# FFN pipeline rescheduling: VectorE weight sums for the seven-product pairs, split SiLU tiles, and moved residual, right-sum and gate-up operand steps

A Trainium2 kernel in raw Bass, reviewed for correctness before it was run.

## The reference

~~~python
import jax, jax.numpy as jnp
from jax import lax
import numpy as np
D_MODEL = 2048
BATCH = 1
SEQ = 256
DEPTH = 1
D_FF = 5632
CONV_WIDTH = 1024
CONV_K = 3
N_HEADS = 16
N_KV = 4
GROUP = N_HEADS // N_KV
HEAD_DIM = 64
ATTN_WIDTH = N_HEADS * HEAD_DIM
MIX_WIDTH = CONV_WIDTH + ATTN_WIDTH
KV_WIDTH = N_KV * HEAD_DIM
CMP_BLOCK = 32
CMP_STRIDE = 16
CMP_HIDDEN = 256
SLC_BLOCK = 64
SLC_TOPK = 16
N_LOCAL = 2
WINDOW = 512
Q_BLOCK = 128
N_GATES = 3
ROPE_THETA = 10000.0
EPS = 1e-6
NEG = -1e30
FORCE = 1e9
IN_WIDTH = 3 * CONV_WIDTH + ATTN_WIDTH + 6 * KV_WIDTH + N_GATES * N_HEADS
kernel_name = "hybrid_conv_nsa_macaron"
def rmsnorm(x, g):
    xf = x.astype(jnp.float32)
    y = xf * lax.rsqrt(jnp.mean(xf * xf, axis=-1, keepdims=True) + EPS)
    return (y * g.astype(jnp.float32)).astype(x.dtype)
def swiglu(h, wg, wu, wd):
    return (jax.nn.silu(h @ wg) * (h @ wu)) @ wd
def rope_tables(s):
    pos = jnp.arange(s, dtype=jnp.float32)
    inv = ROPE_THETA ** (-jnp.arange(0, HEAD_DIM, 2, dtype=jnp.float32) / HEAD_DIM)
    ang = pos[:, None] * inv[None, :]
    return jnp.cos(ang), jnp.sin(ang)
def apply_rope(x, cos, sin):
    x1, x2 = jnp.split(x, 2, axis=-1)
    c = cos[None, :, None, :]
    s = sin[None, :, None, :]
    return jnp.concatenate([x1 * c - x2 * s, x2 * c + x1 * s], axis=-1).astype(x.dtype)
def masked_softmax(s, mask):
    s = jnp.where(mask, s.astype(jnp.float32), NEG)
    return jax.nn.softmax(s, axis=-1) * mask
def short_conv_mixer(h, b_gate, c_gate, conv_w):
    u = c_gate * h
    y = lax.conv_general_dilated(
        u, conv_w[:, None, :].astype(u.dtype), window_strides=(1,),
        padding=[(CONV_K - 1, 0)], dimension_numbers=("NWC", "WIO", "NWC"),
        feature_group_count=CONV_WIDTH)
    return b_gate * y
def compress(tok, w1, w2, pe):
    s = tok.shape[1]
    n_cmp = (s - CMP_BLOCK) // CMP_STRIDE + 1
    idx = jnp.arange(n_cmp)[:, None] * CMP_STRIDE + jnp.arange(CMP_BLOCK)[None, :]
    blocks = tok[:, idx] + pe[None, None, :, None, :]
    hid = jax.nn.gelu(jnp.einsum('bnlhd,ldf->bnhf', blocks, w1))
    return jnp.einsum('bnhf,fd->bnhd', hid, w2)
def nsa_attention(q, kc, vc, ks, vs, kw, vw, gates):
    bsz, s = q.shape[0], q.shape[1]
    n_cmp = kc.shape[1]
    n_slc = s // SLC_BLOCK
    top_k = min(SLC_TOPK, n_slc)
    n_qb = s // Q_BLOCK
    q = (q * (HEAD_DIM ** -0.5)).reshape(bsz, s, N_KV, GROUP, HEAD_DIM)
    gates = gates.reshape(bsz, s, N_KV, GROUP, N_GATES)
    cmp_start = jnp.arange(n_cmp) * CMP_STRIDE
    cmp_end = cmp_start + CMP_BLOCK - 1
    slc_start = jnp.arange(n_slc) * SLC_BLOCK
    overlap = jnp.clip(jnp.minimum(cmp_start[:, None] + CMP_BLOCK, slc_start[None, :] + SLC_BLOCK)
                       - jnp.maximum(cmp_start[:, None], slc_start[None, :]), 0, None)
    overlap = overlap.astype(jnp.float32) / CMP_BLOCK
    ks_blk = ks.reshape(bsz, n_slc, SLC_BLOCK, N_KV, HEAD_DIM).transpose(0, 3, 1, 2, 4)
    vs_blk = vs.reshape(bsz, n_slc, SLC_BLOCK, N_KV, HEAD_DIM).transpose(0, 3, 1, 2, 4)
    kw_pad = jnp.pad(kw, ((0, 0), (WINDOW, 0), (0, 0), (0, 0)))
    vw_pad = jnp.pad(vw, ((0, 0), (WINDOW, 0), (0, 0), (0, 0)))
    bi = jnp.arange(bsz)[:, None, None, None]
    hi = jnp.arange(N_KV)[None, None, :, None]
    jblk = jnp.arange(n_slc)
    def block(c):
        s0 = c * Q_BLOCK
        qc = lax.dynamic_slice_in_dim(q, s0, Q_BLOCK, axis=1)
        gc = lax.dynamic_slice_in_dim(gates, s0, Q_BLOCK, axis=1)
        t = s0 + jnp.arange(Q_BLOCK)
        sc = jnp.einsum('bqhgd,bnhd->bqhgn', qc, kc)
        mc = (cmp_end[None, :] <= t[:, None])[None, :, None, None, :]
        pc = masked_softmax(sc, mc)
        o_cmp = jnp.einsum('bqhgn,bnhd->bqhgd', pc.astype(vc.dtype), vc)
        imp = jnp.einsum('bqhgn,nj->bqhj', pc, overlap)
        tb = t // SLC_BLOCK
        forced = (jblk[None, :] == 0) | ((jblk[None, :] <= tb[:, None])
                                         & (jblk[None, :] > tb[:, None] - N_LOCAL))
        valid = slc_start[None, :] <= t[:, None]
        imp = jnp.where(forced[None, :, None, :], FORCE, imp)
        imp = jnp.where(valid[None, :, None, :], imp, NEG)
        top_val, top_idx = lax.top_k(imp, top_k)
        sel_ok = top_val > 0.5 * NEG
        k_sel = ks_blk[bi, hi, top_idx]
        v_sel = vs_blk[bi, hi, top_idx]
        k_sel = k_sel.reshape(bsz, Q_BLOCK, N_KV, top_k * SLC_BLOCK, HEAD_DIM)
        v_sel = v_sel.reshape(bsz, Q_BLOCK, N_KV, top_k * SLC_BLOCK, HEAD_DIM)
        pos = top_idx[..., None] * SLC_BLOCK + jnp.arange(SLC_BLOCK)
        ms = sel_ok[..., None] & (pos <= t[None, :, None, None, None])
        ms = ms.reshape(bsz, Q_BLOCK, N_KV, 1, top_k * SLC_BLOCK)
        ss = jnp.einsum('bqhgd,bqhmd->bqhgm', qc, k_sel)
        ps = masked_softmax(ss, ms)
        o_slc = jnp.einsum('bqhgm,bqhmd->bqhgd', ps.astype(v_sel.dtype), v_sel)
        kwc = lax.dynamic_slice_in_dim(kw_pad, s0, Q_BLOCK + WINDOW, axis=1)
        vwc = lax.dynamic_slice_in_dim(vw_pad, s0, Q_BLOCK + WINDOW, axis=1)
        p = s0 - WINDOW + jnp.arange(Q_BLOCK + WINDOW)
        dist = t[:, None] - p[None, :]
        mw = ((dist >= 0) & (dist < WINDOW) & (p >= 0)[None, :])[None, :, None, None, :]
        sw = jnp.einsum('bqhgd,bkhd->bqhgk', qc, kwc)
        pw = masked_softmax(sw, mw)
        o_win = jnp.einsum('bqhgk,bkhd->bqhgd', pw.astype(vwc.dtype), vwc)
        o = gc[..., 0:1] * o_cmp + gc[..., 1:2] * o_slc + gc[..., 2:3] * o_win
        return o.reshape(bsz, Q_BLOCK, ATTN_WIDTH)
    out = lax.map(block, jnp.arange(n_qb))
    return out.transpose(1, 0, 2, 3).reshape(bsz, s, ATTN_WIDTH)
def hybrid_mixer(h, w_in, conv_w, cmp_k_w1, cmp_k_w2, cmp_k_pe, cmp_v_w1, cmp_v_w2,
                 cmp_v_pe, conv_out_norm, attn_out_norm, w_out, cos, sin):
    bsz, s, _ = h.shape
    proj = h @ w_in
    sizes = [CONV_WIDTH, CONV_WIDTH, CONV_WIDTH, ATTN_WIDTH] + [KV_WIDTH] * 6
    cuts = list(np.cumsum(sizes))
    (c_h, c_b, c_c, q, k_c, v_c, k_s, v_s, k_w, v_w, g) = jnp.split(proj, cuts, axis=-1)
    y_conv = short_conv_mixer(c_h, c_b, c_c, conv_w)
    hd = lambda a, n: a.reshape(bsz, s, n, HEAD_DIM)
    q = apply_rope(hd(q, N_HEADS), cos, sin)
    k_c = apply_rope(hd(k_c, N_KV), cos, sin)
    k_s = apply_rope(hd(k_s, N_KV), cos, sin)
    k_w = apply_rope(hd(k_w, N_KV), cos, sin)
    kc = compress(k_c, cmp_k_w1, cmp_k_w2, cmp_k_pe)
    vc = compress(hd(v_c, N_KV), cmp_v_w1, cmp_v_w2, cmp_v_pe)
    gates = jax.nn.sigmoid(g).reshape(bsz, s, N_HEADS, N_GATES)
    y_attn = nsa_attention(q, kc, vc, k_s, hd(v_s, N_KV), k_w, hd(v_w, N_KV), gates)
    y = jnp.concatenate([rmsnorm(y_conv, conv_out_norm), rmsnorm(y_attn, attn_out_norm)], axis=-1)
    return y @ w_out
def setup_inputs(seed: int = 0) -> dict:
    key = jax.random.key(seed)
    ks = jax.random.split(key, 24)
    f32 = jnp.float32
    nrm = lambda k, shape, scale: (jax.random.normal(k, shape, f32) * scale)
    gain = lambda k, n: 1.0 + 0.02 * jax.random.normal(k, (DEPTH, n), f32)
    L = DEPTH
    return {
        "x": jax.random.normal(ks[0], (BATCH, SEQ, D_MODEL), f32),
        "ffn1_norm": gain(ks[1], D_MODEL),
        "ffn1_wg": nrm(ks[2], (L, D_MODEL, D_FF), D_MODEL ** -0.5),
        "ffn1_wu": nrm(ks[3], (L, D_MODEL, D_FF), D_MODEL ** -0.5),
        "ffn1_wd": nrm(ks[4], (L, D_FF, D_MODEL), D_FF ** -0.5),
        "mix_norm": gain(ks[5], D_MODEL),
        "w_in": nrm(ks[6], (L, D_MODEL, IN_WIDTH), D_MODEL ** -0.5),
        "conv_w": nrm(ks[7], (L, CONV_K, CONV_WIDTH), CONV_K ** -0.5),
        "cmp_k_w1": nrm(ks[8], (L, CMP_BLOCK, HEAD_DIM, CMP_HIDDEN), (CMP_BLOCK * HEAD_DIM) ** -0.5),
        "cmp_k_w2": nrm(ks[9], (L, CMP_HIDDEN, HEAD_DIM), CMP_HIDDEN ** -0.5),
        "cmp_k_pe": nrm(ks[10], (L, CMP_BLOCK, HEAD_DIM), 0.1),
        "cmp_v_w1": nrm(ks[11], (L, CMP_BLOCK, HEAD_DIM, CMP_HIDDEN), (CMP_BLOCK * HEAD_DIM) ** -0.5),
        "cmp_v_w2": nrm(ks[12], (L, CMP_HIDDEN, HEAD_DIM), CMP_HIDDEN ** -0.5),
        "cmp_v_pe": nrm(ks[13], (L, CMP_BLOCK, HEAD_DIM), 0.1),
        "conv_out_norm": gain(ks[14], CONV_WIDTH),
        "attn_out_norm": gain(ks[15], ATTN_WIDTH),
        "w_out": nrm(ks[16], (L, MIX_WIDTH, D_MODEL), MIX_WIDTH ** -0.5),
        "ffn2_norm": gain(ks[17], D_MODEL),
        "ffn2_wg": nrm(ks[18], (L, D_MODEL, D_FF), D_MODEL ** -0.5),
        "ffn2_wu": nrm(ks[19], (L, D_MODEL, D_FF), D_MODEL ** -0.5),
        "ffn2_wd": nrm(ks[20], (L, D_FF, D_MODEL), D_FF ** -0.5),
        "final_norm": 1.0 + 0.02 * jax.random.normal(ks[21], (D_MODEL,), f32),
    }
def reference(x, ffn1_norm, ffn1_wg, ffn1_wu, ffn1_wd, mix_norm, w_in, conv_w,
              cmp_k_w1, cmp_k_w2, cmp_k_pe, cmp_v_w1, cmp_v_w2, cmp_v_pe,
              conv_out_norm, attn_out_norm, w_out, ffn2_norm, ffn2_wg, ffn2_wu,
              ffn2_wd, final_norm):
    cos, sin = rope_tables(x.shape[1])
    for i in range(DEPTH):
        x = x + 0.5 * swiglu(rmsnorm(x, ffn1_norm[i]), ffn1_wg[i], ffn1_wu[i], ffn1_wd[i])
        x = x + hybrid_mixer(rmsnorm(x, mix_norm[i]), w_in[i], conv_w[i],
                             cmp_k_w1[i], cmp_k_w2[i], cmp_k_pe[i],
                             cmp_v_w1[i], cmp_v_w2[i], cmp_v_pe[i],
                             conv_out_norm[i], attn_out_norm[i], w_out[i], cos, sin)
        x = x + 0.5 * swiglu(rmsnorm(x, ffn2_norm[i]), ffn2_wg[i], ffn2_wu[i], ffn2_wd[i])
    return rmsnorm(x, final_norm)
_drawn_inputs = setup_inputs
def setup_inputs(seed=0):
    import zlib
    import numpy as np
    out = dict(_drawn_inputs(seed))
    spreads = {}
    factors = {'ffn1_norm': 5.03,
     'cmp_k_pe': 5.458,
     'conv_out_norm': 5.827,
     'attn_out_norm': 5.85,
     'ffn2_norm': 8.0,
     'final_norm': 2.747}
    for name, (base, spread) in spreads.items():
        noise = np.random.default_rng([zlib.crc32(name.encode()), seed]).standard_normal(out[name].shape)
        drawn = base * np.exp(spread * noise) if base else spread * noise
        out[name] = __import__('jax').numpy.asarray(drawn.astype(out[name].dtype))
    for name, factor in factors.items():
        out[name] = (out[name] * factor).astype(out[name].dtype)
    return out
~~~

## The kernel before

This version passed the check below.

Parts that the change does not touch are left out, as marked.

~~~python
import concourse.bass as bass
from concourse import mybir
from contextlib import ExitStack
F32 = mybir.dt.float32
F32R = mybir.dt.float32r
BF16 = mybir.dt.bfloat16
ALU = mybir.AluOpType
ACT = mybir.ActivationFunctionType
AX = mybir.AxisListType
P = 128
TOK = 256
NT = TOK // P
DM = 2048
FF = 5632
CH = 512
KD = DM // P
KF = FF // P
NFC = FF // CH
NDC = DM // CH
GK = 2
SLOTS = 4
CONV = 1024
CT = CONV // P
HEADS, KV, GRP, HD = 16, 4, 4, 64
CMP_BLOCK, CMP_STRIDE, CMP_HID = 32, 16, 256
NCMP = (TOK - CMP_BLOCK) // CMP_STRIDE + 1
NCP = 16
SQ = 32
QB = P // SQ
EPS = 1e-6
BIG = 1e30
JD = KD // GK
JF = KF // GK
JH = CT // GK
FFN_GROUPS = 2 * NFC * JD + NDC * JF
PART0 = [0, 6]
PARTN = [6, 5]
CHUNK_SLOTS = 2 * JD
QUADS = [4, 3]
GATE, UP, PAIR, PAIR2 = range(4)
FIRST = [(GATE, 0), (GATE, 1), (UP, 0), (UP, 1), (GATE, 4), (GATE, 5), (UP, 4), (UP, 5),
         (PAIR, 2), (PAIR2, 2), (GATE, 6), (GATE, 7), (PAIR, 3), (PAIR2, 3), (UP, 6), (UP, 7)]
CHUNK = [(GATE, 0), (GATE, 1), (GATE, 4), (GATE, 5), (GATE, 6), (PAIR, 2), (PAIR2, 2), (GATE, 7),
         (UP, 0), (UP, 1), (PAIR, 3), (PAIR2, 3), (UP, 4), (UP, 5), (UP, 6), (UP, 7)]
CHUNK3 = [(GATE, 0), (GATE, 4), (GATE, 5), (GATE, 6), (PAIR, 1), (PAIR2, 1), (GATE, 7), (UP, 0),
          (PAIR, 2), (PAIR2, 2), (UP, 4), (UP, 5), (PAIR, 3), (PAIR2, 3), (UP, 6), (UP, 7)]
THREE = (5, 6, 10)
LATE = (0,) + THREE
H_QUAD = {1: 0, 2: 1, 3: 2}
PAIRS = 2
def chunk_table(n):
    return FIRST if n == 0 else CHUNK3 if n in THREE else CHUNK
def chunk_pairs(n):
    return [p for p, (kind, _) in enumerate(chunk_table(n)) if kind == PAIR]
LEFT, RIGHT = GATE, UP
HALF0 = [(LEFT, 0), (LEFT, 2), (LEFT, 4), (LEFT, 6), (LEFT, 8), (PAIR, 1), (PAIR2, 1), (LEFT, 9),
         (RIGHT, 0), (RIGHT, 2), (PAIR, 3), (PAIR2, 3), (RIGHT, 4), (RIGHT, 6), (PAIR, 5), (PAIR2, 5),
         (RIGHT, 8), (LEFT, 10), (LEFT, 11), (RIGHT, 9), (PAIR, 7), (PAIR2, 7), (RIGHT, 10), (RIGHT, 11)]
DOWN = [[HALF0, HALF0],
        [[(LEFT, 0), (LEFT, 2), (LEFT, 4), (LEFT, 6), (LEFT, 7), (PAIR, 1), (PAIR2, 1), (RIGHT, 0),
          (RIGHT, 2), (RIGHT, 4), (PAIR, 3), (PAIR2, 3), (LEFT, 8), (LEFT, 9), (PAIR, 5), (PAIR2, 5),
          (RIGHT, 6), (RIGHT, 7), (RIGHT, 8), (RIGHT, 9)],
         [(LEFT, 0), (LEFT, 2), (LEFT, 4), (LEFT, 5), (LEFT, 6), (LEFT, 7), (LEFT, 8), (LEFT, 9),
          (PAIR, 1), (PAIR2, 1), (RIGHT, 0), (RIGHT, 2), (PAIR, 3), (PAIR2, 3)]
         + [(RIGHT, q) for q in (4, 5, 6, 7, 8, 9)]]]
HALF = [len(DOWN[part][0]) for part in range(2)]
def down_job(part):
    return [(h, p, kind, q) for h in range(NDC // 2) for p, (kind, q) in enumerate(DOWN[part][h])]
def chunk_slot(n):
    return CHUNK_SLOTS * n + (len(down_job(0)) if n >= PART0[1] else 0)
def down_slot(part, h=0):
    return chunk_slot(PART0[part] + PARTN[part] - 1) + CHUNK_SLOTS + h * HALF[part]
def left_end(part, h):
    return max(p for p, (kind, _) in enumerate(DOWN[part][h]) if kind in (LEFT, PAIR2)) + 1
def last_pair(part, h):
    return max(p for p, (kind, _) in enumerate(DOWN[part][h]) if kind == PAIR)
def left_steps(part):
    table = {}
    for h in range(NDC // 2):
        for k in range(5):
            at = h * HALF[part] + left_end(part, h) + 2 + k
            table.setdefault(min(at, 2 * HALF[1] - 1) if part else at, []).append((h, k))
    return table
def pairs():
    slots, jobs = [], []
    for part in range(2):
        for n in range(PART0[part], PART0[part] + PARTN[part]):
            slots += [chunk_slot(n) + p for p in chunk_pairs(n)]
            jobs.append(n)
        for h in range(NDC // 2):
            slots += [down_slot(part, h) + p for p, (kind, _) in enumerate(DOWN[part][h]) if kind == PAIR]
            jobs.append(("down", part, h))
    return slots, jobs
PAIR_SLOTS, PAIR_JOBS = pairs()
def pair_no(f, c):
    return f * len(PAIR_SLOTS) + PAIR_SLOTS.index(c - FFN0[f])
def job_no(f, key):
    return f * len(PAIR_JOBS) + PAIR_JOBS.index(key)
def quad_no(f, n):
    part = int(n >= PART0[1])
    q = n - PART0[part]
    return f * sum(QUADS) + part * QUADS[0] + q if q < QUADS[part] else None
R_FFN1B, R_CONV, R_ATT, R_FFN2B = range(4)
def resid(stage, n):
    return NT * (stage * NDC + n + 1)
MIX0 = FFN_GROUPS
N_IN = 11
IN_COL = [4096, 3072, 3584, 4608, 5120, 2560, 512, 2048, 0, 1536, 1024]
KC, Q0, Q1, KS, KW, CC_UP, CH_UP, CC_LO, CH_LO, CB_UP, CB_LO = range(N_IN)
GU_AT = 3
X0_AT = 22
TURN_STEPS = [0, 1, 2, 3, 7]
def mixer_order():
    order = [(("in", jb), j) for jb in range(KS) for j in range(JD)]
    k_slots = [(("in", jb), j) for jb in (KS, KW) for j in range(JD)]
    order += k_slots[:1]
    for j in range(JD):
        order += [(("cmp",), j)] + k_slots[3 * j // 2 + 1:3 * (j + 1) // 2 + 1]
    order += k_slots[3 * JD // 2 + 1:]
    order += [(("in", jb), j) for jb in range(KW + 1, N_IN) for j in range(JD)]
    for half in range(2):
        order += [(("out", n), 2 * half + j) for n in ((1, 0) if half == 0 else (0, 1)) for j in range(JH // 2)]
    order += [(("out", n), j) for n in range(2, 2 * NDC) for j in range(JH)]
    return order
MIX_ORDER = mixer_order()
AT = {key: MIX0 + n for n, key in enumerate(MIX_ORDER)}
FFN0 = [0, MIX0 + len(MIX_ORDER)]
END = FFN0[1] + FFN_GROUPS
OUT0 = AT[("out", 1), 0]
WARM = [7, 6]
TICK0 = AT[("in", CH_UP), 4]
UNITS = NT * KV
PARK_AT = [AT[("in", Q0), 0] + 2 * n for n in range(2 * NDC)]
BACK_AT = [OUT0 - 1 + n for n in range(2 * NDC)]
def started(jb):
    return AT[("in", jb), 0]
def done(*job):
    return max(c for (jb, _), c in AT.items() if jb == job) + 1
def projections(jb):
    return NT * (jb if jb > CH_LO else jb + 1)
GATE_COL = 5632
NG = 3 * HEADS
CONV_K_ORDER = [2, 3, 0, 1]
V_FFN1, V_MIX, V_FFN2, V_CONVW, V_GC, V_GA, V_PEK, V_PEV, NVEC = 0, 16, 32, 48, 72, 80, 88, 104, 120
C_ID, C_CAUSAL, C_CMASK, C_BMASK, C_VALID, C_COS, C_SIN, C_ONE = 0, 128, 256, 288, 292, 294, 422, 550
NCONST = 551
RS_FFN1, RS_MIX, RS_CONV, RS_ATT, RS_FFN2, RS_FINAL = range(6)
TICKS = GRP * (UNITS - 1) + 10
# ... lines 149 to 160 left out
def mixer_banks():
# ... lines 162 to 168 left out
    for m in range(TICKS):
        if output_at(m) is not None:
            uses.append((("O", output_at(m)), 5))
        if fill_at(m) is not None:
            uses.append((("PT",) + fill_at(m), 4))
        if m < NT * HEADS:
# ... lines 175 to 178 left out
    first = {4: 2 * NDC, 5: 2 * NDC, 6: 0, 7: 0}
    seen, table = dict(first), {}
    for key, bank in uses:
        table[key] = (bank, seen[bank])
        seen[bank] += 1
    return table, extra, seen
def count(c, i=None, per=0):
    return c if i is None else i * per + c
def build_program(nc, a, out):
    USE, EXTRA, seen = mixer_banks()
    X_USE = {4: (0, NDC, seen[4]), 5: (0, NDC, seen[5])}
# ... lines 190 to 201 left out
    x_parked = nc.dram_tensor("x_parked", (NT, P, DM), F32, kind="Internal").ap().rearrange("t p d -> p t d")
# ... lines 203 to 336 left out
    with ctx:
        ps = ctx.enter_context(nc.psum_tensor("ps", [P, 8, CH], F32))
        sem = lambda n: ctx.enter_context(nc.semaphore(n))
# ... lines 340 to 464 left out
        def _(sp):
# ... lines 466 to 481 left out
            def ffn(f):
                c0 = FFN0[f]
                for p, (kind, q) in enumerate(FIRST):
                    if f == 0 and p % 2 == 0 and p < 2 * NDC:
                        load_x(p // 2)
                    if f == 0 and p == 0:
                        sp.dma_start(raw[:, 0, 1, :], wg[0][:, 1, 0:CH]).then_inc(landed[0], 16)
                    else:
                        w = wg[f] if kind in (GATE, PAIR) else wu[f]
                        load(c0 + p, w[:, GK * q:GK * q + GK, 0:CH])
                for part in range(2):
# ... lines 493 to 495 left out
                    for n in range(first, first + chunks):
                        for p, (kind, q) in enumerate(chunk_table(n)):
                            w = wg[f] if kind in (GATE, PAIR) else wu[f]
                            load(c0 + chunk_slot(n) + p, w[:, GK * q:GK * q + GK, n * CH:n * CH + CH])
                    c = c0 + down_slot(part)
# ... lines 501 to 602 left out
        def _(pe):
            mm = nc.tensor.matmul
            def group(c, i, per, hi, lo, k, banks, first, last, tiles=range(NT), signal=group_done, opened=(), skip=False):
                pe.wait_ge(lo_ready, count(c + 1, i, per))
                s = c % SLOTS
                for kk in range(GK):
                    for t, bank in enumerate(banks):
                        if t not in tiles:
                            continue
                        o = ps[:, bank, :]
                        x_hi = hi[:, k + kk, t * P:t * P + P]
                        x_lo = lo[:, k + kk, t * P:t * P + P]
                        begin = first and kk == 0 and t not in opened
                        mm(o, x_hi, w_hi[:, s, kk, :], start=begin, stop=False, skip_group_check=skip)
                        mm(o, x_hi, w_lo[:, s, kk, :], start=False, stop=False, skip_group_check=skip)
                        ins = mm(o, x_lo, w_hi[:, s, kk, :], start=False, stop=last and kk == GK - 1,
                                 skip_group_check=skip)
                if signal is not None:
                    ins.then_inc(signal, 1)
            def seven_products(f, c, hi, lo, k, s_hi, s_lo, job, first, last, i=None, opens=None, hold=None):
# ... lines 623 to 639 left out
                product(PROD5, sm(1), d(T1), first, last)
                if hold is not None:
                    hold()
                product(PROD7, sm(3), d(T3), first, last)
# ... lines 644 to 721 left out
            def ffn(f):
# ... lines 723 to 730 left out
                ready = set()
                for p, (kind, q) in enumerate(FIRST):
                    if kind in (GATE, UP) and q not in ready:
                        x_operand(which, q)
                        ready.add(q)
                    if f == 1 and p == 2:
                        pe.wait_ge(resid_done, resid(R_ATT, NDC - 1))
                    if p == chunk_pairs(0)[0]:
                        pe.wait_ge(hs_lo_ready, f + 1)
                        for b in range(2):
                            pe.wait_ge(free[4 + b], operand_use(which, b, NDC - 1) + 1)
                            if f == 1:
                                pe.wait_ge(free[6 + b], seen[6 + b])
                    if kind == PAIR:
                        first = p == chunk_pairs(0)[0]
                        seven_products(f, c + p, hT_hi, hT_lo, GK * q, hs_hi[:, H_QUAD[q], :, :],
                                       hs_lo[:, H_QUAD[q], :, :], job_no(f, 0), first, not first, opens=False,
                                       hold=(lambda: pe.wait_ge(vecs_ready, 2)) if f == 0 and first else None)
                    elif kind in (GATE, UP) and (f or p):
                        group(c + p, None, 0, hT_hi, hT_lo, GK * q, [2 * kind, 2 * kind + 1], q == 0,
                              p == len(FIRST) - 1, skip=True)
                    if f == 0 and p in (2, 4):
                        x_transposes(0, p // 2 + 1)
# ... lines 754 to 757 left out
                def chunk(n, i=None):
# ... lines 759 to 763 left out
                    at_ = chunk_pairs(n)
                    for p, (kind, q) in enumerate(chunk_table(n)):
                        if p == at_[0]:
                            if n == PART0[1]:
                                pe.wait_ge(right_read, NT * (2 * f + 2))
                            else:
                                pe.wait_ge(gu_done, count(2 * (NFC * f + n), i, 2))
                        if kind == PAIR:
                            h = H_QUAD[q]
                            seven_products(f, c + p, hT_hi, hT_lo, GK * q, hs_hi[:, h, :, :], hs_lo[:, h, :, :],
                                           job_no(f, n), p == at_[0], p == at_[-1], i)
                        elif kind in (GATE, UP):
                            group(c + p, i, CHUNK_SLOTS, hT_hi, hT_lo, GK * q, [2 * kind, 2 * kind + 1], q == 0,
                                  kind == UP and p == len(CHUNK) - 1, opened=(0,) if kind == UP else (), skip=True)
                def down(part):
                    c = FFN0[f] + down_slot(part)
                    chunks_done = NFC * f + PART0[part] + PARTN[part]
                    at_ = [[p for p, (kind, _) in enumerate(table) if kind == PAIR] for table in DOWN[part]]
                    order = down_job(part)
                    late = [g for g, (_, _, _, q) in enumerate(order) if q >= 2 * PARTN[part] - 2][0]
                    pe.wait_ge(silu_done, 2 * chunks_done)
                    pe.wait_ge(gu_lo, chunks_done - 1)
                    for g, (h, p, kind, q) in enumerate(order):
                        if g == late:
                            pe.wait_ge(gu_lo, chunks_done)
# ... lines 789 to 800 left out
                        if f == part == h == 1 and p >= HALF[part] - SLOTS:
                            continue
                        if kind == PAIR:
                            seven_products(f, c + g, guT_hi, guT_lo, GK * q, gs_hi[:, q // 2, :, :],
                                           gs_lo[:, q // 2, :, :], job_no(f, ("down", part, h)), p == at_[h][0],
                                           p == at_[h][-1])
                        elif kind in (LEFT, RIGHT):
                            group(c + g, None, 0, guT_hi, guT_lo, GK * q, [2 * kind, 2 * kind + 1], q == 0,
                                  kind == RIGHT and p == HALF[part] - 1, opened=(0,) if kind == RIGHT else (),
                                  skip=True)
                        if f == 0 and part == 1 and g in (X0_AT, len(order) - 1):
                            x_transposes(1, int(g > X0_AT))
                    if f == part == 1:
                        tail = [(c + g, job_[3]) for g, job_ in enumerate(order)][-SLOTS:]
                        for t in range(NT):
                            for c1, q in tail:
                                ends = c1 == END - 1
                                signal = group_done if t == NT - 1 else first_tile_done if ends else None
                                group(c1, None, 0, guT_hi, guT_lo, GK * q, [2, 3], False, ends, tiles=[t],
                                      signal=signal, skip=True)
                chunk(1)
# ... lines 822 to 839 left out
            def kvd_transposes(n):
                bank, u = USE["kvd", n]
                if n == 0:
                    pe.wait_ge(prod_free, len(PAIR_JOBS))
                pe.wait_ge(kvd_ready, NT)
                to_bank(bank, u)
# ... lines 846 to 922 left out
            def tick(m):
                if output_at(m) is not None:
                    weighted_values(output_at(m))
                if fill_at(m) is not None:
                    prob_transposes(*fill_at(m))
                if m < NT * HEADS:
# ... lines 929 to 1073 left out
        def _(act):
# ... lines 1075 to 1131 left out
            def hi_pair2(c, i=None):
# ... lines 1133 to 1135 left out
                act.activation(w_hi[:, s, 1, :], raw[:, s, 1, :], ACT.Copy).then_inc(hi_ready, 1)
            def slot(f, c, kind, i=None):
                if kind == PAIR2:
                    hi_pair2(c, i)
                    wt_high(f, c - 1, 1, i)
                else:
                    hi(c, i, CHUNK_SLOTS)
                    if kind == PAIR:
                        wt_high(f, c, 0, i)
            def product1_copy(f, key, last, i=None):
# ... lines 1146 to 1150 left out
            def hs_high(f):
                act.wait_ge(hs_ready, f + 1)
                act.activation(hs_hi[:, :, :, :], hs[:, :, :, :], ACT.Copy).then_inc(hs_hi_ready, 1)
            def silu(f, n, i=None, tiles=range(NT)):
                if n == 0:
                    act.wait_ge(rs_done, (RS_FFN2 if f else RS_FFN1) + 1)
                else:
                    act.wait_ge(gu_squares, count(NFC * f + n, i, 1))
                for t in tiles:
                    act.wait_ge(gate_added, count(2 * (NFC * f + n) + t + 1, i, 2))
                    act.activation(gu[:, t, :], ps[:, t, :], ACT.Silu,
                                   scale=rs[:, RS_FFN2 if f else RS_FFN1, t:t + 1]).then_inc(silu_done, 1)
            def late_silu(f, n, t):
                if t == 0:
                    product1_copy(f, n, FFN0[f] + chunk_slot(n) + chunk_pairs(n)[-1])
                silu(f, n, tiles=(t,))
            def gu_operand(f, n, i=None):
                act.wait_ge(gu_moved, count(16 * QB * QB * (NFC * f + n + 1), i, 16 * QB * QB))
# ... lines 1169 to 1174 left out
            def gs_high(n, quad, i=None):
                q = n - PART0[int(n >= PART0[1])]
                if quad is not None:
                    act.wait_ge(gs_ready, count(quad + 1, i, 1))
                    dst, src = [buf[:, q, :, :] if i is None else buf[:, bass.ds(i + q, 1), :, :].rearrange(
                        "p q s t -> p (q s) t") for buf in (gs_hi, gs)]
                    act.activation(dst, src, ACT.Copy).then_inc(gs_hi_ready, 1)
            def ffn(f):
                c = FFN0[f]
                phase = RS_FFN2 if f else RS_FFN1
                if f == 0:
                    def x_ready(n):
                        act.wait_ge(x_landed[n], 16)
                        if n == 0:
                            act.wait_ge(x_half_landed, 16)
                            act.wait_ge(warm_done, 2)
                    sq = [lambda n=n: square(RS_FFN1, n, lambda: x_ready(n)) for n in range(NDC)]
                    op = [lambda n=n: x_operand(0, n) for n in range(NDC)]
                    first_operands()
                    x_operand(0, 0, 1)
                    after = {1: [sq[0]], 2: [op[1]], 3: [sq[1]], 4: [op[2], lambda: hs_high(0)],
                             5: [sq[2]], 6: [op[3], sq[3]], 7: [lambda: root(RS_FFN1)], 10: [vectors]}
                else:
                    after = {2: [lambda: x_square(RS_FFN2, NDC - 1, resid(R_ATT, NDC - 1))], 3: [lambda: hs_high(1)],
                             5: [lambda: x_operand(2, NDC - 1)], 6: [lambda: root(RS_FFN2)]}
                for p, (kind, _) in enumerate(FIRST):
                    if f or p:
                        slot(f, c + p, kind)
                    for g in after.get(p, ()):
                        g()
                def chunk(n, i=None):
                    c = FFN0[f] + chunk_slot(n)
                    gu_at = 10 if n in THREE else 12
                    for p, (kind, _) in enumerate(chunk_table(n)):
                        slot(f, c + p, kind, i)
                        if n - 1 in LATE and n != PART0[1] and p < NT:
                            late_silu(f, n - 1, p)
                        if n != PART0[1]:
                            if p == gu_at:
                                gu_operand(f, n - 1, i)
                            if p == gu_at + 1:
                                gs_high(n - 1, quad_no(f, n - 1), i)
                        if n == PART0[1] and p == 0:
                            product1_copy(f, ("down", 0, 1), c - HALF[0] + last_pair(0, 1))
                        if p == 14 and n not in LATE:
                            product1_copy(f, n, c + chunk_pairs(n)[-1], i)
                        if p == 15 and n not in LATE:
                            silu(f, n, i)
                def down(part):
                    c = FFN0[f] + down_slot(part)
                    n_last = PART0[part] + PARTN[part] - 1
                    copies = {h * HALF[part] + left_end(part, h) + 2: h for h in range(NDC // 2)}
                    for g, (h, p, kind, _) in enumerate(down_job(part)):
                        slot(f, c + g, kind)
                        if n_last in LATE and g < NT:
                            late_silu(f, n_last, g)
                        if g == (12 if part == 0 else 10):
                            gu_operand(f, n_last)
                        if g in copies:
                            h1 = copies[g]
                            product1_copy(f, ("down", part, h1), c + h1 * HALF[part] + last_pair(part, h1))
                        if part == 1:
                            for n, g1 in enumerate((23, 25, 39)):
                                if g == g1 and (f or n < 2):
                                    x_square(RS_FINAL if f else RS_MIX, n, resid(R_FFN2B if f else R_FFN1B, n))
                            if f == 0 and g == X0_AT + 4:
                                x_operand(1, 0)
                chunk(1)
                with act.Fori(0, QUADS[0] - 1) as i:
                    chunk(2, i)
                for n in range(QUADS[0] + 1, PARTN[0]):
                    chunk(n)
                down(0)
                chunk(PART0[1])
                chunk(PART0[1] + 1)
                with act.Fori(0, QUADS[1] - 1) as i:
                    chunk(PART0[1] + 2, i)
# ... lines 1252 to 1419 left out
            def mixer():
# ... lines 1421 to 1432 left out
                for m in range(TICKS):
                    if output_at(m) is not None:
                        put(TICK0 + 3 + m, lambda u=output_at(m): shift_halves(u))
                for jb in range(N_IN):
# ... lines 1437 to 1476 left out
                for m in range(TICKS):
                    if fill_at(m) is not None:
                        put(TICK0 + 2 + m, lambda m=m: prob_high(*fill_at(m)))
                for n in range(NDC - 1):
# ... lines 1481 to 1516 left out
        def _(dve):
# ... lines 1518 to 1543 left out
            OP_X = {0: 0, 1: 2 * NDC, 2: 2 * (2 * NDC)}
# ... lines 1545 to 1559 left out
                if cols > 1:
                    seq(nc.vector.tensor_reduce(var[:, phase, :], ssq[:, phase, :, 0:cols], axis=AX.X, op=ALU.add))
                    src = var[:, phase, :]
                else:
                    src = ssq[:, phase, :, 0]
                nc.vector.tensor_scalar(var[:, phase, :], src, 1.0 / width, EPS, ALU.mult,
                                        ALU.add).then_inc(var_done, 1)
            def inverse_root(phase):
                dve.wait_ge(root_done, phase + 1)
                nc.vector.reciprocal(rs[:, phase, :], var[:, phase, :]).then_inc(rs_done, 1)
                dve.wait_ge(rs_done, phase + 1)
            def weight_sums(f, c, i=None):
                s, no = c % SLOTS, pair_no(f, c)
                for u in range(2):
                    dve.wait_ge(landed[s + u], landed_value(c + u, i, CHUNK_SLOTS))
                if no:
                    dve.wait_ge(pair_done, count(no, i, PAIRS))
                w = raw[:, s:s + 2, :, :].rearrange("p u k n -> p (u k) n")
                tt(wt[:, T1:T3 + 1, :], w[:, 2, :].unsqueeze(1).to_broadcast([P, 2, CH]), w[:, 0::3, :],
                   ALU.subtract).then_inc(t1_ready, 1)
                dve.wait_ge(t1_ready, count(no + 1, i, PAIRS))
                tt(wt[:, T2, :], w[:, 3, :], wt[:, T1, :], ALU.subtract).then_inc(t2_ready, 1)
                dve.wait_ge(t2_ready, count(no + 1, i, PAIRS))
                tt(wt[:, T4, :], w[:, 1, :], wt[:, T2, :], ALU.subtract).then_inc(t_ready, 1)
            def wt_low(f, c, half, i=None):
                dve.wait_ge(t_hi_ready, count(2 * pair_no(f, c) + half + 1, i, 2 * PAIRS))
                sl = slice(2 * half, 2 * half + 2)
                tt(wt_lo[:, sl, :], wt[:, sl, :], wt_hi[:, sl, :].bitcast(F32),
                   ALU.subtract).then_inc(t_lo_ready, 1)
            def slot(f, c, kind, next_kind, i=None):
                if kind == PAIR2:
                    s = c % SLOTS
                    dve.wait_ge(hi_ready, count(c + 1, i, CHUNK_SLOTS))
                    tt(w_lo[:, s, 1, :], raw[:, s, 1, :], w_hi[:, s, 1, :].bitcast(F32),
                       ALU.subtract).then_inc(lo_ready, 1)
                    wt_low(f, c - 1, 1, i)
                else:
                    lo(c, i, CHUNK_SLOTS)
                    if kind == PAIR:
                        wt_low(f, c, 0, i)
                if next_kind == PAIR:
                    weight_sums(f, c + 1, i)
            def h_sums(f):
                for b in range(2):
                    dve.wait_ge(free[4 + b], operand_use(2 if f else 0, b, 1) + 1)
                pick = lambda buf: buf[:, 2:8, :].rearrange("p (q r) t -> p q r t", q=3)
                h = h_sum[:, :, :].rearrange("p q (r t) -> p q r t", r=2)
                tt(h, pick(hT_hi).bitcast(F32), pick(hT_lo).bitcast(F32), ALU.add).then_inc(hs_full, 1)
                dve.wait_ge(hs_full, f + 1)
                block_ = lambda t, kk: h[:, :, kk, t * P:t * P + P]
                o = lambda n: hs[:, :, n - 1, :]
                tt(o(1), block_(1, 0), block_(1, 1), ALU.add).then_inc(hs1_ready, 1)
                tt(o(3), block_(1, 0), block_(0, 0), ALU.subtract)
                dve.wait_ge(hs1_ready, f + 1)
                tt(o(2), o(1), block_(0, 0), ALU.subtract).then_inc(hs2_ready, 1)
                dve.wait_ge(hs2_ready, f + 1)
                tt(o(4), block_(0, 1), o(2), ALU.subtract).then_inc(hs_ready, 1)
            def hs_low(f):
                dve.wait_ge(hs_hi_ready, f + 1)
                tt(hs_lo[:, :, :, :], hs[:, :, :, :], hs_hi[:, :, :, :].bitcast(F32),
                   ALU.subtract).then_inc(hs_lo_ready, 1)
            def product_sums(f, key, i=None):
                no = count(job_no(f, key) + 1, i, 1)
                tt(z[:, 0, :], ps[:, PROD6, :], z[:, 0, :], ALU.add).then_inc(prod_d, 1)
                dve.wait_ge(prod_d, no)
                tt(z[:, 1, :], ps[:, PROD7, :], z[:, 0, :], ALU.add).then_inc(prod_e, 1)
                dve.wait_ge(prod_e, no)
            def right_sums(f, key, i=None):
                no = count(job_no(f, key) + 1, i, 1)
                tt(z[:, 0, :], ps[:, PROD5, :], z[:, 0, :], ALU.add).then_inc(prod_f, 1)
                dve.wait_ge(prod_f, no)
# ... lines 1631 to 1693 left out
            def gu_sums(f, n, quad, i=None):
                if quad is not None:
                    dve.wait_ge(gu_moved, count(16 * QB * QB * (NFC * f + n + 1), i, 16 * QB * QB))
                    _, buf, _ = gs_parts(n, i)
# ... lines 1698 to 1705 left out
            def gu_operand(f, n, quad, i=None):
# ... lines 1707 to 1710 left out
                ins = tt(split(guT_lo[:, sl, :]), gu_raw[:, :, :, :].rearrange("p t a (k s) -> p k (t a) s", s=SQ),
                         split(guT_hi[:, sl, :].bitcast(F32)), ALU.subtract)
                if quad is not None:
                    dve.wait_ge(gs_hi_ready, count(quad + 1, i, 1))
                    low, buf, high = gs_parts(n, i)
# ... lines 1716 to 1723 left out
            def residual(n, done, pair, scale):
                dve.wait_ge(group_done, done)
                for t in range(NT):
                    xs = x[:, t, n * CH:n * CH + CH]
                    stt(out=xs, in0=ps[:, 2 * pair + t, :], scalar=scale(t), in1=xs,
                        op0=ALU.mult, op1=ALU.add).then_inc(resid_done, 1)
            half = lambda t: 0.5
            def final_gains(n):
                dve.wait_ge(g_fin_landed, 16)
                dve.wait_ge(resid_done, resid(R_FFN2B, n))
                for t in range(NT):
                    cols = slice(n * CH, n * CH + CH)
                    tt(y_fin[:, t, cols], x[:, t, cols], g_fin[:, cols], ALU.mult).then_inc(xg_ready, 1)
            def ffn(f):
                c = FFN0[f]
                if f == 0:
                    first_operands()
                    x_operand(0, 0, 1)
                    op = [lambda n=n: x_operand(0, n) for n in range(NDC)]
                    after = {2: [op[1]], 3: [lambda: h_sums(0)], 4: [op[2]], 5: [lambda: hs_low(0)],
                             6: [op[3], lambda: variance(RS_FFN1, DM, NDC)],
                             7: [lambda: inverse_root(RS_FFN1)]}
                else:
                    after = {1: [lambda: residual(NDC - 1, FFN0[1], 1, att_scale)], 2: [lambda: h_sums(1)],
                             3: [lambda: hs_low(1)], 4: [lambda: variance(RS_FFN2, DM, 3 * NDC)],
                             5: [lambda: x_operand(2, NDC - 1)], 7: [lambda: inverse_root(RS_FFN2)]}
                for p, (kind, _) in enumerate(FIRST):
                    if f == 0 and p == 0:
                        continue
                    slot(f, c + p, kind, None)
                    for g in after.get(p, ()):
                        g()
                    if p + 1 < len(FIRST) and FIRST[p + 1][0] == PAIR:
                        weight_sums(f, c + p + 1)
                def chunk(n, i=None):
                    c = FFN0[f] + chunk_slot(n)
                    table = chunk_table(n)
                    gu_at = 10 if n in THREE else 12
                    for p, (kind, _) in enumerate(table):
                        slot(f, c + p, kind, table[p + 1][0] if p + 1 < len(table) else None, i)
                        if n == PART0[1]:
                            if p in TURN_STEPS:
                                left_residual(f, 0, 1, TURN_STEPS.index(p))
                            if p == 3:
                                right_residual(f, 1)
                        else:
                            if n - 1 in LATE and p == 0:
                                gate_products(f, n - 1)
                            if n - 1 in LATE and p == 1:
                                right_sums(f, n - 1)
                            if p == 2:
                                up_products(f, n - 1, i)
                                up(f, n - 1, i)
                            if p == 3:
                                gu_transpose(f, n - 1, i)
                            if p == gu_at:
                                gu_sums(f, n - 1, quad_no(f, n - 1), i)
                            if p == gu_at + 1:
                                gu_operand(f, n - 1, quad_no(f, n - 1), i)
                        if p == 14 and n not in LATE:
                            gate_products(f, n, i)
                            right_sums(f, n, i)
                def down(part):
                    c = FFN0[f] + down_slot(part)
                    n_last = PART0[part] + PARTN[part] - 1
                    order = down_job(part)
                    steps_at = left_steps(part)
                    for g, (h, p, kind, _) in enumerate(order):
                        slot(f, c + g, kind, order[g + 1][2] if g + 1 < len(order) else None)
                        if n_last in LATE and g == 0:
                            gate_products(f, n_last)
                        if n_last in LATE and g == 1:
                            right_sums(f, n_last)
                        if g == 2:
                            up_products(f, n_last)
                            up(f, n_last)
                        if g == 3:
                            gu_transpose(f, n_last)
                        if g == (12 if part == 0 else 10):
                            gu_operand(f, n_last, None)
                        if g in steps_at:
                            for step in steps_at[g]:
                                left_residual(f, part, *step)
                        if part == 0 and g == HALF[0] + 4:
                            right_residual(f, 0)
                        if part == 1:
                            if g == HALF[1] + 2:
                                residual(1, FFN0[f] + down_slot(1, 1), 1, half)
                            if f == 0 and g == X0_AT + 4:
                                x_operand(1, 0)
                            if f == 1 and g in (23, 25, 39):
                                final_gains((23, 25, 39).index(g))
                chunk(1)
                with dve.Fori(0, QUADS[0] - 1) as i:
                    chunk(2, i)
                for n in range(QUADS[0] + 1, PARTN[0]):
                    chunk(n)
                down(0)
# ... lines 1822 to 2087 left out
            def mixer():
# ... lines 2089 to 2148 left out
                for m in range(TICKS):
                    if fill_at(m) is not None:
                        put(TICK0 + 2 + m, lambda m=m: prob_low(*fill_at(m)))
                    if m < NT * HEADS:
# ... lines 2153 to 2213 left out
_INS = ['x', 'ffn1_norm', 'ffn1_wg', 'ffn1_wu', 'ffn1_wd', 'mix_norm', 'w_in', 'conv_w', 'cmp_k_w1', 'cmp_k_w2',
        'cmp_k_pe', 'cmp_v_w1', 'cmp_v_w2', 'cmp_v_pe', 'conv_out_norm', 'attn_out_norm', 'w_out', 'ffn2_norm',
        'ffn2_wg', 'ffn2_wu', 'ffn2_wd', 'final_norm']
def kernel(**inputs):
# ... lines 2218 to 2223 left out
    for name in _INS + ["shape_consts"]:
        v = shape_constants() if name == "shape_consts" else _np.ascontiguousarray(inputs[name])
        arrays[f"in_{name}_dram"] = v
        args[name] = nc.dram_tensor(f"in_{name}_dram", v.shape, _mybir.dt.from_np(v.dtype), kind="ExternalInput").ap()
    out = nc.dram_tensor("out_0_dram", (1, TOK, DM), _mybir.dt.from_np(_np.dtype("float32")),
# ... lines 2229 to 2233 left out
~~~

## The change

The change rebalances the VectorE and ScalarE streams of the two FFNs without changing the arithmetic. The low part of a PAIR slot is now produced before the weight sums, so it need not wait for the second slot of the pair to land. The second SiLU tile of an ordinary chunk moves into the first slot of the next chunk, and `right_sums` moves one slot later. In the three-pair chunks 5 and 10 the gate-up operand of the chunk before is prepared one slot earlier, and the last left-residual step at the turn between parts moves to slot 14.

~~~diff
--- before.py
+++ after.py
@@ -108,9 +108,9 @@
 IN_COL = [4096, 3072, 3584, 4608, 5120, 2560, 512, 2048, 0, 1536, 1024]
 KC, Q0, Q1, KS, KW, CC_UP, CH_UP, CC_LO, CH_LO, CB_UP, CB_LO = range(N_IN)
 GU_AT = 3
 X0_AT = 22
-TURN_STEPS = [0, 1, 2, 3, 7]
+TURN_STEPS = [0, 1, 2, 3, 14]
 def mixer_order():
     order = [(("in", jb), j) for jb in range(KS) for j in range(JD)]
     k_slots = [(("in", jb), j) for jb in (KS, KW) for j in range(JD)]
     order += k_slots[:1]
@@ -1203,13 +1203,15 @@
                     for g in after.get(p, ()):
                         g()
                 def chunk(n, i=None):
                     c = FFN0[f] + chunk_slot(n)
-                    gu_at = 10 if n in THREE else 12
+                    gu_at = 9 if n in THREE else 12
                     for p, (kind, _) in enumerate(chunk_table(n)):
                         slot(f, c + p, kind, i)
                         if n - 1 in LATE and n != PART0[1] and p < NT:
                             late_silu(f, n - 1, p)
+                        if n - 1 not in LATE and p == 0:
+                            silu(f, n - 1, i, tiles=(1,))
                         if n != PART0[1]:
                             if p == gu_at:
                                 gu_operand(f, n - 1, i)
                             if p == gu_at + 1:
@@ -1218,9 +1220,9 @@
                             product1_copy(f, ("down", 0, 1), c - HALF[0] + last_pair(0, 1))
                         if p == 14 and n not in LATE:
                             product1_copy(f, n, c + chunk_pairs(n)[-1], i)
                         if p == 15 and n not in LATE:
-                            silu(f, n, i)
+                            silu(f, n, i, tiles=(0,))
                 def down(part):
                     c = FFN0[f] + down_slot(part)
                     n_last = PART0[part] + PARTN[part] - 1
                     copies = {h * HALF[part] + left_end(part, h) + 2: h for h in range(NDC // 2)}
@@ -1585,9 +1587,9 @@
                 dve.wait_ge(t_hi_ready, count(2 * pair_no(f, c) + half + 1, i, 2 * PAIRS))
                 sl = slice(2 * half, 2 * half + 2)
                 tt(wt_lo[:, sl, :], wt[:, sl, :], wt_hi[:, sl, :].bitcast(F32),
                    ALU.subtract).then_inc(t_lo_ready, 1)
-            def slot(f, c, kind, next_kind, i=None):
+            def slot(f, c, kind, i=None):
                 if kind == PAIR2:
                     s = c % SLOTS
                     dve.wait_ge(hi_ready, count(c + 1, i, CHUNK_SLOTS))
                     tt(w_lo[:, s, 1, :], raw[:, s, 1, :], w_hi[:, s, 1, :].bitcast(F32),
@@ -1595,11 +1597,10 @@
                     wt_low(f, c - 1, 1, i)
                 else:
                     lo(c, i, CHUNK_SLOTS)
                     if kind == PAIR:
+                        weight_sums(f, c, i)
                         wt_low(f, c, 0, i)
-                if next_kind == PAIR:
-                    weight_sums(f, c + 1, i)
             def h_sums(f):
                 for b in range(2):
                     dve.wait_ge(free[4 + b], operand_use(2 if f else 0, b, 1) + 1)
                 pick = lambda buf: buf[:, 2:8, :].rearrange("p (q r) t -> p q r t", q=3)
@@ -1749,19 +1750,16 @@
                              5: [lambda: x_operand(2, NDC - 1)], 7: [lambda: inverse_root(RS_FFN2)]}
                 for p, (kind, _) in enumerate(FIRST):
                     if f == 0 and p == 0:
                         continue
-                    slot(f, c + p, kind, None)
+                    slot(f, c + p, kind)
                     for g in after.get(p, ()):
                         g()
-                    if p + 1 < len(FIRST) and FIRST[p + 1][0] == PAIR:
-                        weight_sums(f, c + p + 1)
                 def chunk(n, i=None):
                     c = FFN0[f] + chunk_slot(n)
-                    table = chunk_table(n)
-                    gu_at = 10 if n in THREE else 12
-                    for p, (kind, _) in enumerate(table):
-                        slot(f, c + p, kind, table[p + 1][0] if p + 1 < len(table) else None, i)
+                    gu_at = 9 if n in THREE else 12
+                    for p, (kind, _) in enumerate(chunk_table(n)):
+                        slot(f, c + p, kind, i)
                         if n == PART0[1]:
                             if p in TURN_STEPS:
                                 left_residual(f, 0, 1, TURN_STEPS.index(p))
                             if p == 3:
@@ -1781,16 +1779,17 @@
                             if p == gu_at + 1:
                                 gu_operand(f, n - 1, quad_no(f, n - 1), i)
                         if p == 14 and n not in LATE:
                             gate_products(f, n, i)
+                        if p == 15 and n not in LATE:
                             right_sums(f, n, i)
                 def down(part):
                     c = FFN0[f] + down_slot(part)
                     n_last = PART0[part] + PARTN[part] - 1
                     order = down_job(part)
                     steps_at = left_steps(part)
                     for g, (h, p, kind, _) in enumerate(order):
-                        slot(f, c + g, kind, order[g + 1][2] if g + 1 < len(order) else None)
+                        slot(f, c + g, kind)
                         if n_last in LATE and g == 0:
                             gate_products(f, n_last)
                         if n_last in LATE and g == 1:
                             right_sums(f, n_last)
~~~

## The check

The check is the build for the chip, then a run in the instruction-level simulator with its race detector on. The run must end, and the outputs must be finite and agree with the reference within bounds. The ways it can end:

A. it passes
B. a data race: two accesses to the same memory (SBUF, PSUM or DRAM) that nothing orders, a PSUM bank conflict among them
C. a semaphore race: a wait that different increments can meet, or an increment or clear that is not ordered with a wait and can change what the wait sees
D. deadlock or hang: instructions wait on each other for ever, whether the build finds the cycle, the simulator stops, or the run times out
E. NaN or inf turns up in an output or on the way
F. wrong values: finite, but they differ from the reference by more than the check allows
G. a read of memory that was never written or still holds another tile's data, or an access out of bounds
H. the build refuses the kernel: no space, an operand or instruction that the hardware rules do not allow, or a check of the builder such as low-precision accumulation
I. the chip stops the program with an error

## The review, before the run

**1. `raw` slots of a pair (least trusted).** `weight_sums(f, c)` reads `raw[:, s:s + 2, :, :]`, which covers slots `c` and `c + 1`. The last subtraction takes `w[1]`, which is `raw[:, s, 1, :]`.

Previously the sums ran at the end of the preceding slot (or just before the PAIR slot in `FIRST`), ahead of `lo(c)`. Any consumer of `lo_ready >= c + 1` therefore came after those reads. The new order is `lo(c, i, CHUNK_SLOTS)`, `weight_sums(f, c, i)`, `wt_low(f, c, 0, i)`. The `lo_ready` increment for slot `c` now fires before the sums read the same slot.

The SP body of `load` is left out. Its visible calls pass only a slot number and a source, for example `load(c0 + p, w[...])`, with no kind and no pair number. The natural reuse guard for a four-slot ring is `lo_ready >= c - SLOTS + 1`, because `lo` is the last ordinary reader and already follows `hi_ready`.

With numbers: in `FIRST` the pair sits at p = 8, so c = 8 and s = 0. `lo(8)` raises `lo_ready` to 9, and SP may then issue load 12 into `raw[:, 0]`. VectorE may still be waiting for `landed[1]` or `t1_ready`, or may be reading `raw[:, 0]`. In chunk 1 the pair is c = 21, s = 1, and load 25 needs only `lo_ready >= 22`. `t_ready` and `pair_done` come too late to help unless SP waits on them.

A guard on `group_done` for the pair's second slot would close this, since the PE pair consumes `wt`. It would also waste the prefetch, so it is less likely. The explicit wait on both `landed[s + u]` suggests that the sums were designed to run before `lo`. The Trainium skill's "DMA: Bandwidth & Descriptors" says a DMA's semaphore wait happens on the issuing sequencer, so nothing later holds that write back. The slot of PAIR2 is safe, because its `lo_ready` increment still follows the sums.

**2. `TURN_STEPS` 7 to 14.** Chunk 6 uses `CHUNK3`, with pairs at 4, 8 and 12. Step 4 at p = 7 preceded the `lo` work needed by the last pair. At p = 14 it follows everything that pair needs. If step 4 read `z[:, 0]`, the `product1_copy` in chunk 7 would not be ordered after it through the PE. It cannot free gate banks 0 and 1: PE needs those at p = 0, and the old p = 7 would already have deadlocked. It is probably an SBUF residual, but its body is hidden.

**3. Split SiLU.** Chunks 1 to 4 and 7 to 9 are the non-late ones. Tile 0 runs at their p = 15. Tile 1 runs at p = 0 of chunks 2 to 5 and 8 to 10. In the loops, `silu(f, n - 1, i, tiles=(1,))` uses bases 1 and 7 with stride 2 on `gate_added`, so each tile runs once, in order. Chunks 1, 6 and 7 are excluded by `n - 1 not in LATE`. ScalarE does `hi` for slot 0 of the next chunk first, which needs only older PE groups, so no cycle appears.

**4. `right_sums` at p = 15.** It still follows `gate_products` and precedes `up_products` at p = 2 of the next chunk. PE's next first pair is at p = 4 or 5, so a later release only stalls it. The late chunks already use a one-slot gap.

**5. `gu_at = 9`.** Both engines move together: `gu_sums` at 9, then `gs_high` and the VectorE `gu_operand` at 10. Chunk 6 skips this work. The wait on `gu_moved` still guards it.

**6. Pair deadlock.** ScalarE's `wt_high` waits for the sums. The sums wait for `landed` of c + 1 and for the previous `pair_done`. `lo(c)` needs only `hi(c)`, which ScalarE issues before `wt_high`. There is no cycle.

**7. Numerics, shapes and buffers.** No operand expression changes. `wt` reuse is still guarded by `pair_done`, and no new memory is read.

Chances: A 0.27, B 0.60, C 0.02, D 0.05, E 0.01, F 0.03, G 0.01, H 0.005, I 0.005.

Forecast: B.

## The result

The version failed with a data race.

~~~text
RaceCondition: Single-core race (core 0)
WRITE(raw_62) without proper synchronization with prior op READ(raw_62) which is DVE instruction #37, but this WRITE is only synchronized with DVE instructions through #36. The current op is SDMA packets on HWDGE queue of SP (qSPDynamicHW) engines 0,1,2,3,4,5,6,7,8,9,10,11,12,13,14,15 (#18 on engine 0).
Prior Instruction I-13120 : DVE TensorTensor wait:S[landed1]>=48 out=[dt.float32@wt_80_set:[[2048, 128], [1, 1024]]] in=[dt.float32@raw_62_set+1024:[[4096, 128], [0, 2], [1, 512]], dt.float32@raw_62_set:[[4096, 128], [1536, 2], [1, 512]]] op=AluOpType.subtract  update:S[t1_ready]++1
Current Instruction I-154 :  SP DMACopy wait:S[lo_ready]>=9 out=[dt.float32@raw_62_set:[[4096, 128], [512, 2], [1, 512]]] in=[dt.float32@in_ffn1_wg_dram_set+4325376:[[5632, 128], [720896, 2], [1, 512]]] queue=qSPDynamicHW mode=Copy oob_is_err=True cce_op=AluOpType.bypass single_packet=False ant_dge_precooked=True  update:S[landed0]+=16
  Fi
~~~

## The repair

A later version passed the same check. Against the failing version:

~~~diff
--- before.py
+++ after.py
@@ -457,21 +457,24 @@
         dve_step = sem("dve_step")
         def landed_value(c, i=None, per=0):
             extra = sum(AT[("cmp",), j] <= c and AT[("cmp",), j] % SLOTS == c % SLOTS for j in range(JD))
             return count(16 * (c // SLOTS + 1 + extra), i, 16 * per // SLOTS)
         T1, T3, T2, T4 = range(4)
         PROD1, PROD6, PROD5, PROD7 = 4, 5, 6, 7
         block = ctx.enter_context(nc.Block())
         @block.sync
         def _(sp):
-            def load(c, src, i=None, per=0, halves=None):
+            def load(c, src, halves=None):
                 if c >= SLOTS:
-                    sp.wait_ge(lo_ready, count(c - SLOTS + 1, i, per))
+                    sp.wait_ge(lo_ready, c - SLOTS + 1)
+                for f in range(2):
+                    if c - SLOTS - FFN0[f] in PAIR_SLOTS:
+                        sp.wait_ge(t_ready, pair_no(f, c - SLOTS) + 1)
                 s = c % SLOTS
                 if halves is None:
                     sp.dma_start(raw[:, s, :, :], src).then_inc(landed[s], 16)
                 else:
                     sp.dma_start(raw[:, s, :, 0:CMP_HID], halves[0]).then_inc(landed[s], 16)
                     sp.dma_start(raw[:, s, :, CMP_HID:CH], halves[1]).then_inc(landed[s], 16)
             def load_x(n):
                 lo = n * CH
                 if n == 0:
~~~

## Why

**The fault.** The change moves one call in VectorE's `slot`. In the passing version `weight_sums(f, c + 1)` ran at the end of the preceding slot, or just before the PAIR slot in `FIRST`. It therefore came before `lo` of the pair's first slot. The new order is `lo(c, i, CHUNK_SLOTS)`, then `weight_sums(f, c, i)`, then `wt_low(f, c, 0, i)`.

SP refills a `raw` slot under one guard. The repair's removed line shows it: `sp.wait_ge(lo_ready, count(c - SLOTS + 1, i, per))`. That wait covered the sums only because VectorE, which runs in order, issued them before the `lo` that raises `lo_ready`. After the move the count rises first and the sums read the slot afterwards.

**The numbers.** In `FIRST` the first pair is `(PAIR, 2)` at p = 8, so c = 8 and s = 0.

- The first subtraction of `weight_sums` reads `w[:, 2, :]` and `w[:, 0::3, :]`. The tool prints these reads at offset 1024 and at offset 0 with step 1536. Elements 0 to 511 belong to slot 0.
- Its wait `S[landed1]>=48` fits c + 1 = 9: slot 1, 16 · (9 // 4 + 1) = 48.
- The write covers the whole of slot 0. Its wait `S[lo_ready]>=9` fits c = 12: 12 − 4 + 1 = 9.
- Its source offset 4325376 divided by the row length 5632 is 768, which is block 6 of 128 rows. That is `GK * q` for q = 3, the `(PAIR, 3)` at p = 12.

The write is ordered after VectorE "through #36", while the read is #37. This agrees with #36 being the last instruction of `lo(8)`, although the body of `lo` is left out. The last subtraction, which forms `T4` from `w[:, 1, :]`, reads slot 0 later still and has the same exposure. The printed report names one conflict and does not name that one.

**The repair.** These lines remove the fault:

`if c - SLOTS - FFN0[f] in PAIR_SLOTS:`
`sp.wait_ge(t_ready, pair_no(f, c - SLOTS) + 1)`

`t_ready` is raised by the `T4` subtraction, the last of the three. It waits for `t2_ready`, whose instruction waits for `t1_ready`, so the count implies that all the sums' reads are over. For c = 12 the test finds 8 in `PAIR_SLOTS`, and the wait is `t_ready` ≥ 1. The values run over both FFNs, because `pair_no` adds `f * len(PAIR_SLOTS)`.

No cycle arises. The sums of pair 8 need slots 8 and 9, which SP issues before load 12.

This is a cure: the reader now signals the writer, and the new VectorE order is kept. The second slot of a pair needs no added wait, because its `lo_ready` increment still follows the sums.

Dropping `i` and `per` from `load` does not bear on the fault. Without `i`, `count` returns its first argument, and the visible FFN calls pass none. The moves of `TURN_STEPS`, `gu_at`, the SiLU tiles and `right_sums` are unchanged in the version that passed, so they are not the cause.

**Not settled.** Whether each later pair would have raised its own report was not run; by the same arithmetic load 25 against the pair at c = 21 is exposed too. Putting the sums back before `lo` in `slot` would also restore the old ordering, but that form is not run.

## On a chip

It can do harm: load 12 could replace weights of slot 0 while the sums still read them, which gives wrong values with no error. The Trainium skill's "VectorE: DVE Perf Modes" gives about (N+151)/0.96 ns for an fp32 two-input op, so the `T4` read of slot 0 starts roughly 1.9 µs after the sums begin, while "DMA: Bandwidth & Descriptors" puts the first byte of a DMA from SP at about 0.6 µs. That the overlap happens on a chip rests on these figures and the code; it was not run.

## The review in hindsight

The review was right, and section 1 decided it. It saw that "The `lo_ready` increment for slot `c` now fires before the sums read the same slot" and inferred SP's guard as `lo_ready >= c - SLOTS + 1`, although the body of `load` is left out. Its worked case, c = 8, s = 0, `lo_ready` at 9 and load 12 into `raw[:, 0]`, is the pair of instructions in the report.

It also noted that `t_ready` would come too late "unless SP waits on them", which is the wait the repair adds. Its judgement that the slot of PAIR2 is safe agrees with the repair, which adds no wait for that slot. The parts it cleared, sections 2 to 5, stayed in the version that passed. No real flaw stands out; the 0.27 left on A reflects the unseen guard.

## What to carry to other kernels

When a reader of a ring buffer is moved within its engine's stream, find the semaphore that lets the buffer be refilled and check that its increment still follows that reader. A count raised by one reader covers another only if the other's reads are over before that increment, whether through order within one engine's stream or through a wait. If the reader must move later, make the refill wait on a signal from the reader's last access, and check that this signal implies that the reader's earlier accesses are over and that it does not depend on the refill or on a load issued after it.
